# A change to a kernel

A Trainium2 kernel in raw Bass. Each change is traced through the code before it is run; then its result is given, and at the end why.

## The inputs

From the reference program:

~~~python
D_MODEL = 1024
BATCH = 1
SEQ = 256
DEPTH = 1
PLE_DIM = 256
HEAD_DIM = 64
A_Q_HEADS = 8
A_KV_HEADS = 2
A_GROUP = A_Q_HEADS // A_KV_HEADS
A_WINDOW = 128
B_HEADS = 8
B_PATTERNS = ((128, 1), (512, 4), (2048, 16))
N_HEADS_TOTAL = A_Q_HEADS + B_HEADS
A_Q = A_Q_HEADS * HEAD_DIM
A_KV = A_KV_HEADS * HEAD_DIM
B_W = B_HEADS * HEAD_DIM
D_IN = A_Q + 2 * A_KV + 3 * B_W
D_MIX = A_Q + B_W
D_FF = 2816
NUM_BUCKETS = 32
MAX_DISTANCE = 2048
BLOCK = 128
EPS = 1e-6
NEG_INF = -1e30
DEPTH_2 = 2
CTX_LEN = 256
GRID_W = 64
N_HEADS = 8
N_KV_HEADS = 2
KV_GROUP = N_HEADS // N_KV_HEADS
HEAD_DIM_2 = 128
ATTN_WIDTH = N_HEADS * HEAD_DIM_2
KV_WIDTH = N_KV_HEADS * HEAD_DIM_2
ROPE_AXIS_DIM = HEAD_DIM_2 // 2
ROPE_THETA = 10000.0
Q_BLOCK = 128
HYENA_WIDTH = D_MODEL // 2
HYENA_PROJ = 3 * HYENA_WIDTH
SHORT_CONV = 3
FILTER_EMB = 33
FILTER_BANDS = (FILTER_EMB - 1) // 2
FILTER_HIDDEN = 64
FILTER_OUT_GAIN = 0.05
DECAY_TARGET = 1e-2
FAST_DECAY_PCT = 0.3
SLOW_DECAY_PCT = 1.5
def setup_inputs(seed=0):
    out = dict(first_inputs(seed))
    for name, value in second_inputs(seed + 1).items():
        if name != "x":
            out[name + "_2"] = value
    return out
def setup_inputs(seed=0):
    import zlib
    import numpy as np
    out = dict(_drawn_inputs(seed))
    spreads = {}
    factors = {'sinks': 8.0,
     'ffn2_post_g': 3.675,
     'ple_pre_g': 4.846,
     'ctx_2': 3.844,
     'b_mod_2': 4.042,
     'q_norm_2': 8.0,
     'k_norm_2': 8.0,
     'conv_b_2': 8.0,
     'filt_freq_2': 3.848}
    for name, (base, spread) in spreads.items():
        noise = np.random.default_rng([zlib.crc32(name.encode()), seed]).standard_normal(out[name].shape)
        drawn = base * np.exp(spread * noise) if base else spread * noise
        out[name] = jnp.asarray(drawn.astype(out[name].dtype))
    for name, factor in factors.items():
        out[name] = (out[name] * factor).astype(out[name].dtype)
    return out
~~~

## The kernel

This version passes the check below. Parts that the changes do not touch are left out, as marked.

~~~python
from contextlib import ExitStack
import numpy as np
import concourse.bass as bass
from concourse import mybir
F32 = mybir.dt.float32
F32R = mybir.dt.float32r
ALU = mybir.AluOpType
ACT = mybir.ActivationFunctionType
AX = mybir.AxisListType
P = 128
D = 1024
KT = D // P
TX = 256
TB = 2 * TX
DFF = 2816
FT = DFF // P
EPS = 1e-6
CH = 2048
RING = 3
AHEAD = 2
# ... lines 21 to 57 left out
    col = np.tile(np.arange(64, dtype=np.float32), TX // 64)
# ... lines 59 to 63 left out
    lin = np.linspace(0.0, 1.0, TX, dtype=np.float32)[:, None]
# ... lines 65 to 90 left out
    at, used = {}, []
# ... lines 92 to 107 left out
FIRST, TOTAL = {}, 0
for _name, _n in STAGES:
    FIRST[_name] = TOTAL
# ... lines 111 to 114 left out
OUT_BANK = ((4, 7), (5, 0))
# ... lines 116 to 125 stand in the diff
FILTER_LOADS = 16 * 11
SWAP = [p ^ 1 for p in range(32)]
HY_FIRST = (("hy", 4), ("hy", 6), ("hy", 8), ("hy", 10))
# ... lines 129 to 135 stand in the diff
X_SHARED = (3, 5, 7)
# ... lines 137 to 146 left out
LATER_RING = 4
# ... lines 148 to 169 left out
def lin(i, step, const):
    return const if i is None else i * step + const
# ... lines 172 to 185 left out
def two_blocks_kernel(nc, d):
    with ExitStack() as ctx:
        sems = {}
        def S(name):
            if name not in sems:
                sems[name] = ctx.enter_context(nc.semaphore(name))
            return sems[name]
        K = 1024
# ... lines 194 to 196 left out
        def at(name, shape, off, dt=F32):
            assert off + 4 * int(np.prod(shape[1:])) <= slab, name
            return nc.alloc_sbuf_tensor_at(name, shape, dt, offset=base + off)
        X = at("X", [P, KT, TB], 0)
# ... lines 201 to 206 left out
        AHI2, ALO2 = AHL2[:, 0, :, :], AHL2[:, 1, :, :]
# ... lines 208 to 219 left out
        A = 144 * K
# ... lines 221 to 226 left out
        LRAW = [at(f"LRAW{n}", [P, 4, TX], off * K) for n, off in enumerate((120, 124, 128, 188))]
        LACC = [at(f"LACC{n}", [P, 4, TX], off * K) for n, off in enumerate((132, 136, 140, 176, 180, 184))]
        MROW1 = at("MROW1", [P, 512], 200 * K)
        SQ1, SQ2 = at("SQ1", [P, KT, TX], A), at("SQ2", [P, KT, TB], A)
# ... lines 231 to 251 left out
        FWS = [at("FWS0", [P, 2, HW], A + 44 * K), at("FWS1", [P, 2, HW], 136 * K)]
        HBR = [at("HBR0", [1, HW], 138 * K), at("HBR1", [1, HW], 140 * K)]
        ZF = [at("ZF0", [FH + FE, P], A + 31 * K), at("ZF1", [FH + FE, P], 136 * K)]
        FW = [[at(f"FW{l}{i}", [P, FH], off + 256 * i) for i in range(3)] for l, off in enumerate((129 * K, 137 * K))]
# ... lines 256 to 261 stand in the diff
        A2HI, A2LO = at("A2HI", [P, KT, TB], A + 16 * K, F32R), at("A2LO", [P, KT, TB], A + 32 * K, F32R)
        MG = at("MG", [P, KT, TB], A)
        YF, OUTS = at("YF", [P, KT, TX], A + 16 * K), at("OUTS", [P, 2, D], A + 24 * K)
        GU = at("GU", [P, RING, 2, TX], 192 * K)
        SIL = at("SIL", [P, RING, TB], 192 * K)
# ... lines 267 to 269 left out
        RT = at("RT", [P, TB], 200 * K)
        QROOT = RT[:, TX:TX + P]
        ODD = at("ODD", [P, 2, P], 200 * K)
        PAR = at("PAR", [P, 4, P], 202 * K)
# ... lines 274 to 281 left out
        MOD = sm("MOD", [P, 2, 48, 2])
        GM = sm("GM", [P, 2, 2, 8, 2])
        HG = sm("HG", [P, 2, 8])
        SC = sm("SC", [P, 4 + 8 * 32])
        STD, RC = sm("STD", [P, 32]), sm("RC", [P, 32])
        NM, SMX, RS = sm("NM", [P, 2, 8]), sm("SMX", [P, 2, 8]), sm("RS", [P, 2, 8])
# ... lines 288 to 290 left out
        PS = ctx.enter_context(nc.psum_tensor("PS", [P, 8, 512], F32))
# ... lines 292 to 298 left out
        def over_tiles(ap, n):
            return ap.unsqueeze(1).broadcast_to([P, n, ap.shape[1]])
# ... lines 301 to 319 left out
            return [ring2(j, n)[:, t, :] for t in range(2)]
# ... lines 321 to 326 stand in the diff
            before = max(c for c in range(q) if WIN_BANK[c] == WIN_BANK[q])
# ... lines 328 to 343 left out
        def acc_ready(eng, stage, inst, m, n):
# ... lines 345 to 348 left out
            else:
                eng.wait_ge(S("pe_done"), FIRST[stage] + FT // 2)
        def stat_row(n_norm, t):
            return PS[:, STAT_BANK[n_norm], 0:P * t]
        def rms_row(n_norm):
            return RT[:, 0:TX] if n_norm in COPIED else PS[:, ROW_BANK[n_norm], 0:TX]
        def grouped(n_norm, t):
# ... lines 356 to 362 stand in the diff
                eng.wait_ge(S("mod_used"), MAIN)
            else:
                eng.wait_ge(S("pe_done"), FIRST["mix0"])
# ... lines 366 to 387 left out
        def _(sp):
            def load(i, c, src, dst, half=lambda ap, t: ap[:, t * (ap.shape[1] // 2):(t + 1) * (ap.shape[1] // 2), :]):
                if c >= RING:
                    sp.wait_ge(S("lo_done"), lin(i, 3, split_parts(c - RING)))
                if c < HALVED:
                    for part, sem in enumerate((f"raw{c}", f"raw_end{c}")):
                        ks = slice(KT // 2 * part, KT // 2 * part + KT // 2)
# ... lines 395 to 399 left out
            def cols(w, n_first, k=KT, width=2 * P):
# ... lines 401 to 531 left out
        def _(pool):
# ... lines 533 to 556 left out
            def tap_weights(layer):
                pool.wait_ge(S(("filter", "late")[layer]), FILTER_LOADS)
                for r, op in enumerate((ALU.add, ALU.subtract)):
                    pool.tensor_tensor(FWS[layer][:, r, :], FW4[layer][:, 0:HW], FW4[layer][:, HW:2 * HW], op).then_inc(S("f_w"), 1)
            def x_update(u, ks=range(KT)):
# ... lines 562 to 567 stand in the diff
                    pool.tensor_tensor(SQ2[:, k, TX:TB], X[:, k, TX:TB], RT[:, TX:TB], ALU.mult).then_inc(S("xrc"), 1)
# ... lines 569 to 571 left out
            for h in range(2):
                pool.dma_start(KS[64 - 64 * h:128 - 64 * h, :], Z[64 * h:64 * h + 64, 4, :]).then_inc(S("ks"), 16)
# ... lines 574 to 580 left out
            x_update(2)
# ... lines 582 to 587 stand in the diff
                    front = HY[:, 8:12, TX * g:TX * g + P]
                    back = HY[:, 8:12, TX * g + P:TX * g + TX][:, :, ::-1]
                    for r, op in enumerate((ALU.add, ALU.subtract)):
# ... lines 591 to 608 left out
        def _(act):
            def split_w(i, c):
                if c >= TOTAL:
                    return
                act.wait_ge(S(f"raw{c % RING}"), lin(i, 32, 32 * (c // RING + 1)))
                if c >= RING:
                    act.wait_ge(S("pe_done"), lin(i, 3, c - RING + 1))
                act.activation(WHI[:, c % RING, :], RAW[:, c % RING, :], ACT.Copy).then_inc(S("hi_done"), 1)
# ... lines 617 to 644 left out
            def norm_std(n_norm, t):
                act.wait_ge(S("n_ss"), n_norm + 1)
                if n_norm in ROW_BANK:
                    act.activation(grouped(n_norm, t), PS[:, STAT_BANK[n_norm], 0:32 * t], ACT.Sqrt, scale=1.0 / D, bias=EPSC[:, 0:1])\
                       .then_inc(S("n_std"), 1)
                else:
                    act.activation(RT[:, 0:P * t], stat_row(n_norm, t), ACT.Sqrt, scale=1.0 / D, bias=EPSC[:, 0:1])\
                       .then_inc(S("n_std"), 1)
# ... lines 653 to 655 left out
            def context_row(n_norm):
                act.wait_ge(S("n_bcc"), CTX_DONE[n_norm])
                act.activation(RT[:, TX:TB], PS[:, CTX_BANK[n_norm], 0:TX], ACT.Copy).then_inc(S("n_rtc"), 1)
# ... lines 659 to 816 left out
            def mod_tile(first, k, v):
                return MOD[:, layer, first + k, v:v + 1]
# ... lines 819 to 824 left out
            def modulated(n_norm, inst, which, shift, t, ready, squared=0):
                n = P * t
                squares(lambda k: X[:, k, 0:n], lambda k: SQ2[:, k, 0:n], ready, range(squared, KT))
                norm_std(n_norm, t)
                for k in range(KT):
                    act.wait_ge(S("xm"), KT * inst + k + 1)
                    act.activation(AHI2[:, k, 0:TX], SQ2[:, k, 0:TX], ACT.Identity, bias=mod_tile(shift, k, 0))\
                       .then_inc(S("act_hi"), 1)
                    if t == 4 and k == 1:
                        context_row(n_norm)
                if t == 4 and layer == 0:
                    ctx_modulated(inst, which, shift)
            def ctx_modulated(inst, which, shift, ks=range(KT)):
                for k in ks:
                    act.wait_ge(S("xrc"), KT * inst + k + 1)
                    act.activation(SQ2[:, k, TX:TB], SQ2[:, k, TX:TB], ACT.Identity,
                                   scale=GM[:, layer, which, k, 1:2], bias=mod_tile(shift, k, 1)).then_inc(S("xmc"), 1)
# ... lines 842 to 847 stand in the diff
            for layer in range(2):
                nt = TB if layer == 0 else TX
                y_done = 4 if layer == 0 else 6
                if layer == 0:
# ... lines 852 to 858 stand in the diff
                    act.wait_ge(S("h_ss"), 6 * layer + pair + 1)
                    act.wait_ge(S("qkv_ev"), 6 * layer + pair + 2)
                    q2 = QKV[:, 2 * pair:2 * pair + 2, 0:nt]
                    act.activation(HSQ[:, :, 0:nt], q2, ACT.Square).then_inc(S("h_sq"), 1)
                    act.activation(q2, q2, ACT.Identity, scale=par("q_norm_2", layer)).then_inc(S("h_gain"), 1)
# ... lines 864 to 872 stand in the diff
                    act.wait_ge(S("y_tr"), sum(GROUPS[:layer]) + g + 1)
                    act.activation(VTT[g][:, :, :], PS[:, 4:6, :], ACT.Copy).then_inc(S("y_vt"), 1)
                def odd_part(y):
                    act.wait_ge(S("y_inv"), 4 * layer + y + 1)
                    act.activation(ODD[:, :, :], PS[:, 6, TX:TB].rearrange("p (m n) -> p m n", m=2), ACT.Copy).then_inc(S("y_odd"), 1)
# ... lines 878 to 881 left out
                def gated_hi():
                    act.wait_ge(S("y_h"), y_done)
                    for m in range(HT):
                        act.activation(HHI[:, m, 0:nt], HY[:, 8 + m, 0:nt], ACT.Copy).then_inc(S("hh_hi"), 1)
# ... lines 886 to 911 left out
                def exps(u):
# ... lines 913 to 915 left out
                    for t in range(2):
                        src = PS[:, 2 * s + t, :] if grp == 0 else PS[:, 2 * s, TX * t:TX * t + TX]
                        n = TB if grp == 0 else TX
                        col = h * tq + 2 * grp + t
                        act.activation(PB[:, s, t, 0:n], src, ACT.Exp, scale=RC[:, col:col + 1],
                                       bias=NM[:, s, t:t + 1], accum_out=SMX[:, s, t:t + 1]).then_inc(S("b_ex"), 1)
                for q, (kind, m0) in enumerate(WIN[layer]):
                    c = FIRST[f"win{layer}"] + q
# ... lines 924 to 930 stand in the diff
                        spectrum_out(0, 2)
# ... lines 932 to 951 left out
                    act.wait_ge(S("pe_done"), c + 1)
                    if kind == "hy":
                        hyena_tiles(q, m0)
                    else:
                        act.activation(QKV[:, m0:m0 + 2, 0:win_n(layer, q)], win_out(layer, q), ACT.Copy).then_inc(S("qkv_ev"), 1)
                    if q == KEYS[layer]:
                        act.wait_ge(S("qkv_ev"), 6 * layer + 1)
                        act.activation(key_squares(layer), QKV[:, 8:10, :].rearrange("p a (b n) -> p (a b) n", n=TX), ACT.Square)\
                           .then_inc(S("h_sq"), 1)
# ... lines 961 to 967 stand in the diff
# ... lines 968 to 1030 left out
                if layer == 1:
                    act.activation(A2HI[:, :, TX:WIDE], MOD[:, 1, 24:32, 0:1].broadcast_to([P, KT, 2]), ACT.Copy).then_inc(S("act_hi"), 1)
# ... lines 1033 to 1035 left out
                if layer == 1:
# ... lines 1037 to 1041 left out
                        out_squares([k])
                    split_w(None, FIRST["gu1"] + AHEAD)
                    norm_std(11, 2)
                    for k in range(KT):
                        act.wait_ge(S("xm"), KT * 3 + k + 1)
                        act.activation(AHI2[:, k, 0:TX], SQ2[:, k, 0:TX], ACT.Identity, bias=mod_tile(24, k, 0)).then_inc(S("act_hi"), 1)
                        if k == 4:
                            split_w(None, FIRST["gu1"] + AHEAD + 1)
                else:
                    modulated(9, 1, 1, 24, t, updated, 4)
                inst = 2 + layer
                def silus2(i, j, c):
# ... lines 1054 to 1062 left out
                    act.wait_ge(S("pe_done"), lin(i, 3, c + 1))
                    if j >= RING:
                        act.wait_ge(S("h"), lin(i, 3, FT * inst + j - RING + 1))
# ... lines 1066 to 1077 stand in the diff
                            spectrum_out(1, ct)
# ... lines 1079 to 1081 left out
            squares(lambda k: X[:, k, 0:TX], lambda k: SQ1[:, k, :], lambda k: act.wait_ge(S("xd"), 2 * KT + k + 1))
            act.wait_ge(S("n_ss"), 13)
            act.activation(STD[:, 0:2], PS[:, 6, 0:2], ACT.Sqrt, scale=1.0 / D, bias=EPSC[:, 0:1]).then_inc(S("n_std"), 1)
# ... lines 1085 to 1090 left out
        def _(dve):
            def split_w(i, c):
                if c >= TOTAL:
                    return
                dve.wait_ge(S("hi_done"), lin(i, 3, split_parts(c)))
                dve.tensor_tensor(WLO[:, c % RING, :], RAW[:, c % RING, :], WHI[:, c % RING, :].bitcast(F32), ALU.subtract)\
                   .then_inc(S("lo_done"), 1)
# ... lines 1098 to 1109 left out
            def mod_sums(rows, layer, r):
                g, row, _ = PAR_AT["b_mod_2"]
                bias = PAR[:, g, row + 48 * layer:row + 48 * layer + 48].rearrange("p (r b c) -> p r b c", r=3, b=4)
# ... lines 1113 to 1123 left out
            def later_sums(j):
                for i in range(3 * (j - LATER_AT), 3 * (j - LATER_AT) + 3):
# ... lines 1126 to 1131 left out
                    for v, a in enumerate(later_accs(i)):
                        raw, col = LRAW[i % LATER_RING][:, :, :], SC[:, 4 + 32 * k + v:4 + 32 * k + v + 1]
# ... lines 1134 to 1189 left out
            def norm_row(n_norm, t, between=None):
                dve.wait_ge(S("n_std"), n_norm + 1)
                if n_norm in ROW_BANK:
                    dve.reciprocal(grouped_half(n_norm, 0), grouped_half(n_norm, 0)).then_inc(S("n_rt"), 1)
                    if t == 4:
                        dve.reciprocal(grouped_half(n_norm, 1), grouped_half(n_norm, 1)).then_inc(S("n_rt2"), 1)
                    if between:
                        between()
                    dve.wait_ge(S("n_bc"), ROWS_DONE[n_norm])
                    if n_norm in COPIED:
                        dve.tensor_copy(RT[:, 0:TX], PS[:, ROW_BANK[n_norm], 0:TX]).then_inc(S("n_copy"), 1)
                        dve.wait_ge(S("n_copy"), COPIED.index(n_norm) + 1)
                    return
                dve.reciprocal(RT[:, 0:P * t], RT[:, 0:P * t]).then_inc(S("n_rt"), 1)
                dve.wait_ge(S("n_rt"), n_norm + 1)
# ... lines 1205 to 1275 left out
                    dve.tensor_tensor(GU[:, j % RING, :, :], ringw(j)[:, :, 0:TX], GU[:, j % RING, :, :], ALU.add).then_inc(S("gu_sum"), 1)
# ... lines 1277 to 1429 left out
            def modulated(n_norm, inst, a_inst, which, shift, t, extra=0, between=None):
                halves = t // 2
                norm_row(n_norm, t, between)
                def low(k):
                    dve.wait_ge(S("act_hi"), KT * a_inst + extra + k + 1)
                    dve.scalar_tensor_tensor(out=ALO2[:, k, 0:TX], in0=SQ2[:, k, 0:TX], scalar=MOD[:, layer, shift + k, 0:1],
                                             in1=AHI2[:, k, 0:TX].bitcast(F32), op0=ALU.add, op1=ALU.subtract)\
                       .then_inc(S("act_lo"), 1)
                for k in range(KT):
                    dve.scalar_tensor_tensor(out=SQ2[:, k, 0:TX], in0=X[:, k, 0:TX], scalar=GM[:, layer, which, k, 0:1],
                                             in1=rms_row(n_norm), op0=ALU.mult, op1=ALU.mult).then_inc(S("xm"), 1)
                    if k >= 2:
                        low(k - 2)
                low(KT - 2)
# ... lines 1444 to 1457 stand in the diff
                def keys():
                    dve.wait_ge(S("h_krow"), layer + 1)
                    for kv in range(2):
                        dve.scalar_tensor_tensor(out=QKV[:, 8 + kv, :], in0=QKV[:, 8 + kv, :], scalar=par("k_norm_2", layer),
                                                 in1=key_bank(layer, kv), op0=ALU.mult, op1=ALU.mult).then_inc(S("h_kn"), 1)
                def turned_round(r):
# ... lines 1464 to 1471 left out
                    dve.tensor_tensor(BR[:, :, :], BR[:, :, :], over_tiles(ROPE[:, 1, :], 2), ALU.mult).then_inc(S("h_sin"), 1)
# ... lines 1473 to 1481 left out
# ... lines 1482 to 1490 stand in the diff
                        dve.wait_ge(S("hy_taps"), turn + 1)
                        dve.scalar_tensor_tensor(out=y3[:, :, 0:TX - 1], in0=u3[:, :, 1:TX],
                                                 scalar=par("conv_w_2", 36 * layer + 24 + m), in1=y3[:, :, 0:TX - 1],
                                                 op0=ALU.mult, op1=ALU.add).then_inc(S("hy_taps"), 1)
                        if m >= 8:
                            dve.wait_ge(S("hy_taps"), turn + 2)
                            dve.tensor_tensor(HY[:, m, 0:nt], HY[:, m, 0:nt], HY[:, m - 4, 0:nt], ALU.mult).then_inc(S("hy_v"), 1)
# ... lines 1498 to 1552 left out
                def maxima(u):
# ... lines 1554 to 1559 left out
                    col = h * tq + 2 * grp
                    dve.tensor_tensor(NM[:, s, 0:2], NM[:, s, 2:4], RC[:, col:col + 2], ALU.mult).then_inc(S("b_nm"), 1)
# ... lines 1562 to 1570 left out
                def attended(u):
                    grp, h = units[u]
# ... lines 1573 to 1579 stand in the diff
                            key_roots()
                        elif q == 6:
# ... lines 1582 to 1595 left out
                        elif q == 10:
                            turned_round(2)
                            keys_lo()
                            summed(2)
# ... lines 1600 to 1606 stand in the diff
                            spectra(1)
                            key_roots()
                        elif q == 8:
# ... lines 1610 to 1698 left out
                def gated_update(src, m, gate, sem):
                    for v in range(nt // TX):
                        g = slice(TX * v, TX * v + TX)
                        dve.scalar_tensor_tensor(out=X[:, m, g], in0=src[:, g], scalar=MOD[:, layer, gate + m, v:v + 1],
# ... lines 1703 to 1713 stand in the diff
                for j in range(4):
                    c = FIRST[f"out{layer}"] + j
                    split_w(None, c + AHEAD)
                    for t in range(2):
                        if j == 3 and t == 0:
                            dve.wait_ge(S("out_half"), layer + 1)
                        else:
                            dve.wait_ge(S("pe_done"), c + 1)
# ... lines 1722 to 1725 left out
                dve.wait_ge(S("xo"), xo_now)
# ... lines 1727 to 1733 stand in the diff
                    dve.tensor_copy(STD[:, 16 + 2 * j:18 + 2 * j], ringw(j)[:, :, TX])
                    dve.tensor_tensor(SIL[:, j, :].rearrange("p (t n) -> p t n", t=2), ringw(j)[:, :, 0:TX], over_tiles(RT[:, 0:TX], 2), ALU.mult)\
                       .then_inc(S("gu_sum"), 1)
# ... lines 1737 to 1739 left out
                    dve.scalar_tensor_tensor(out=HB2[:, j, 0:TX], in0=SIL[:, j, TX:TB], scalar=STD[:, 17 + 2 * j:18 + 2 * j],
                                             in1=SIL[:, j, 0:TX], op0=ALU.add, op1=ALU.mult).then_inc(S("h"), 1)
                def hidden2(i, j, c):
# ... lines 1743 to 1748 left out
                    if layer == 1 and i is None and j < UNNORMED:
                        unnormed(j)
# ... lines 1751 to 1757 stand in the diff
                    other = ring2(j, nt)[:, 1:2, :] if layer == 0 else SIL[:, j % RING:j % RING + 1, TX:TB]
                    dve.tensor_tensor(HB2[:, bass.ds(lin(i, 3, j), 1), 0:nt], SIL[:, j % RING:j % RING + 1, 0:nt], other, ALU.mult)\
# ... lines 1760 to 1765 left out
                    later_columns()
# ... lines 1767 to 1781 stand in the diff
            dve.wait_ge(S("out_tr"), 2)
            for a in range(2):
                dve.tensor_scalar(OUTS[:, 0, 512 * a:512 * a + 512], PS[:, OUT_BANK[0][a], :], STD[:, 2:3], None, ALU.mult)\
                   .then_inc(S("out_ev0"), 1)
        @block.tensor
        def _(pe):
# ... lines 1788 to 1796 left out
            def by_columns(i, c, outs, hi, lo, n, k_tiles=KT, width=2 * P, ready=None, between=None):
                chunk_ready(i, c)
                if ready:
                    one_bank = n == TX and len(outs) == 2
                    for k in range(k_tiles):
                        ready(k)
                        for t, out in enumerate(outs):
                            last = product(out, *weights(c, t, k, width), hi[:, k, 0:n], lo[:, k, 0:n],
                                           k == 0 and not (one_bank and t), k == k_tiles - 1, shared=True)
                    last.then_inc(S("pe_done"), 1)
                    return
                for t, out in enumerate(outs):
                    for k in range(k_tiles):
                        last = product(out, *weights(c, t, k, width), hi[:, k, 0:n], lo[:, k, 0:n], k == 0, k == k_tiles - 1)
                    if between and t == 0:
                        between(last)
                last.then_inc(S("pe_done"), 1)
# ... lines 1814 to 1911 left out
            def spare(bank, count):
                for _ in range(count):
                    pe.matmul(PS[:, bank, 0:TX], IDENT[:, :], ONES[:, :].unsqueeze(1).broadcast_to([P, 2, P]), start=True, stop=True)
# ... lines 1915 to 1939 left out
            def n_stat(n_norm):
                return 4 if n_norm in (8, 9, 10) else 2
            def norm_sums(n_norm, t, src, ks=range(KT)):
                for k in ks:
                    pe.wait_ge(S("n_sq"), KT * n_norm + k + 1)
                    v = t // 2
                    for g in range(4):
                        tokens = src[:, k, 0:P * t].rearrange("p (v g n) -> p g v n", v=v, g=4)[:, g, :, :]
                        out = PS[32 * g:32 * g + 32, STAT_BANK[n_norm], 0:64 * v].rearrange("p (v n) -> p v n", v=v)
# ... lines 1949 to 1956 stand in the diff
                        pe.wait_ge(S("n_rt2"), CTX_DONE[n_norm])
                    bank = CTX_BANK[n_norm] if v else ROW_BANK[n_norm]
                    for g in range(4):
                        last = pe.matmul(PS[:, bank, 64 * g:64 * g + 64], IDENT[:, 32 * g:32 * g + 1].broadcast_to([P, P]),
                                         grouped_half(n_norm, v), start=True, stop=True)
                    last.then_inc(S("n_bcc" if v else "n_bc"), 1)
# ... lines 1963 to 1965 left out
            def wait_k(sem, before):
                return lambda k: pe.wait_ge(S(sem), before + k + 1)
# ... lines 1968 to 2180 left out
            for j in range(4):
# ... lines 2182 to 2188 left out
                by_columns(None, FIRST["ple_gate"] + j, [out[:, 0, :], out[:, 1, :]], AHI1, ALO1, TX,
                           ready=wait_k("act_lo", 4 * KT) if j == 0 else None, between=norms)
# ... lines 2191 to 2197 left out
            for layer in range(2):
                nt = TB if layer == 0 else TX
                if layer == 0:
# ... lines 2201 to 2203 left out
                    spare(0, 3)
                    norm_sums(8, 4, SQ2, range(5, KT))
                    spectrum_tile(3, range(1))
# ... lines 2207 to 2219 stand in the diff
                    pe.wait_ge(S("hy_taps"), 24 * layer + 16)
                    for kv in range(2):
# ... lines 2222 to 2234 left out
                def query_sums(pair):
                    pe.wait_ge(S("h_sq"), 5 * layer + pair + 2)
                    for h in (2 * pair, 2 * pair + 1):
                        for t in range(tq):
# ... lines 2239 to 2242 left out
                            else:
                                col = TX + (h - 6) * tq + t
# ... lines 2245 to 2351 left out
                for q, (kind, m0) in enumerate(WIN[layer]):
                    c, n = FIRST[f"win{layer}"] + q, win_n(layer, q)
                    out = win_out(layer, q)
                    outs = [out[:, 0, :], out[:, 1, :]]
                    if layer == 0 and q == 1:
                        pe.wait_ge(S("s_ev"), 4)
                    if 4 <= q <= 10:
                        bank_free(pe, layer, q)
                    if q == 11:
# ... lines 2361 to 2371 stand in the diff
                def values_turned():
# ... lines 2373 to 2407 left out
                hyena_tiles(0, (3,)).then_inc(S("pe_done"), 1)
# ... lines 2409 to 2412 left out
                hyena_tiles(1, range(2, 4)).then_inc(S("pe_done"), 1)
# ... lines 2414 to 2436 left out
                for j in range(4):
# ... lines 2438 to 2446 left out
                    by_columns(None, FIRST[f"out{layer}"] + j, out_tiles(j, nt), AHI2, ALO2, nt,
                               ready=wait_k("mg_lo", KT * layer) if j == 0 else None, between=first_tile if j == 3 else None)
# ... lines 2449 to 2455 left out
                def gained_ready(k):
                    if k == 3:
# ... lines 2458 to 2464 stand in the diff
                    if layer == 1 and i is None and j < UNNORMED:
                        if j == 0:
                            pe.wait_ge(S("xo"), 2 * KT + 6)
                        by_columns(i, c, [ringw(j)[:, t, 0:WIDE] for t in range(2)], A2HI, A2LO, WIDE, ready=gained_ready if j == 0 else None)
# ... lines 2469 to 2475 stand in the diff
                        pe.wait_ge(S("h"), lin(i, 3, FT * inst + j - RING + 1))
                    out = ring2(j, nt)
                    outs = [out[:, 0, :], out[:, 1, :]]
                    if i is None and j == 0 and layer == 0:
                        by_halves(c, outs, AHI2, ALO2, ("act_lo", 6 * KT), ("ctx_lo", KT))
                    else:
                        by_columns(i, c, outs, AHI2, ALO2, nt,
                                   ready=wait_k("act_lo", KT * (6 + 2 * layer)) if i is None and j == 0 else None)
# ... lines 2484 to 2515 left out
~~~

## The check

Each version is built for the chip and then run in the instruction-level simulator with its race detector on. The run must end, and the outputs must be finite and agree with the reference within bounds. A version can fail by a data race, a semaphore race, a deadlock, NaN or inf, wrong values, a read of memory that it has not written, or a refusal by the build. The simulator fills memory that was never written with NaN and refuses most reads of bytes that still belong to an earlier tile. The race detector takes semaphore waits and drains, with what follows from them, as order. Queue order serves between TensorE's matmuls and transposes, except in the row-tile case below; on another engine it does not order a compute instruction's write after an earlier compute instruction's read, whatever the distance. It also counts as data races, when nothing orders them, two engines on one PSUM bank and 32-partition quadrant, reads included; two matmuls from different row tiles of one tiling mode into one bank and quadrant; and two Pool instructions in which different Q7 cores both read or both write the same 16 partitions, the cores being counted from each operand's start partition. A wait on an engine's compute instruction covers its earlier compute instructions. Most reads of SBUF or PSUM bytes last written under another tensor's name are refused, padding included.

## Change 1, to the kernel above

~~~diff
--- before.py
+++ after.py
@@ -116,10 +116,11 @@
 CTX_BANK = {8: 5, 9: 7, 10: 7}
 CTX_DONE = {8: 1, 9: 2, 10: 3}
 ROWS_DONE = {n: i + 1 for i, n in enumerate(ROW_BANK)}
-COPIED = (1, 5, 11)
+COPIED = (1, 5, 10, 11)
 UNNORMED = 2
 WIDE = TX + 2
-NORMED_AT = 9 * KT + 1
+WIN_AT, GU_AT, NORMED_AT = 7 * KT, 8 * KT + 1, 9 * KT + 2
+UNROOTED = 2
 MIX_BANK = (6, 0, 6, 0)
 SCORE_BANK = (0, 3, 0, 0)
 MODC = 24
@@ -129,7 +130,7 @@
 HY_GATE = (("hy", 0), ("hy", 2))
 QUERIES = (("q", 0), ("q", 2), ("q", 4), ("q", 6))
 WIN = (HY_FIRST + (("kv", 8),) + HY_GATE + QUERIES + (("kv", 10),),
-       HY_FIRST + HY_GATE + (("kv", 8),) + QUERIES + (("kv", 10),))
+       (HY_FIRST[1], HY_FIRST[0]) + HY_FIRST[2:] + HY_GATE + (("kv", 8),) + QUERIES + (("kv", 10),))
 WIN_BANK = (0, 2, 4, 6, 0, 2, 0, 2, 0, 2, 0, 4)
 HY_TURN = [{c: n for n, c in enumerate(c for c, (kind, _) in enumerate(w) if kind == "hy")} for w in WIN]
 KEYS = (4, 6)
@@ -256,6 +257,7 @@
         FU = [at("FU0", [P, 4, P], A + 24 * K), at("FU1", [P, 4, P], 132 * K)]
         HA = [at("HA0", [P, 3, P], A + 28 * K), at("HA1", [P, 3, P], 128 * K)]
         HY = at("HY", [P, 12, TB], A + 24 * K)
+        GXHI, GXLO = (at(n, [P, KT, WIDE], A + 16 * K + 4 * KT * WIDE * i, F32R) for i, n in enumerate(("GXHI", "GXLO")))
         YS = at("YS", [P, 2, CTILES, TX], A + 32 * K)
         VTT = [at("VTT0", [P, 2, HW], 128 * K), at("VTT1", [P, 2, HW], 140 * K)]
         UD = at("UD", [P, 2, 2, HT, P], A + 24 * K)
@@ -321,6 +323,8 @@
         def win_out(layer, c):
             b = WIN_BANK[c]
             return PS[:, b:b + 2, :] if win_n(layer, c) == TB else PS[:, b, :].rearrange("p (t n) -> p t n", t=2)
+        def unrooted_out(q):
+            return (PS[:, 2:4, :], PS[:, 1:6:4, :])[q]
         def win_n(layer, c):
             return TB if layer == 0 or WIN[layer][c][0] == "kv" else TX
         def bank_free(eng, layer, q):
@@ -356,7 +360,7 @@
             a = TX if n_norm in COPIED else 0
             return RT[:, a:a + 32 * t]
         def grouped_half(n_norm, v):
-            a = TX if n_norm in COPIED else 64 * v
+            a = (TX if n_norm in COPIED else 0) + 64 * v
             return RT[:, a:a + 64]
         def filter_tables(eng, layer):
             if layer == 0:
@@ -562,6 +566,10 @@
                 for k in ks:
                     pool.wait_ge(S("xt"), KT * u + k + 1)
                     pool.tensor_tensor(X[:, k, 0:TX], X[:, k, 0:TX], TU[:, k, :], ALU.add).then_inc(S("xu"), 1)
+            def x_over_rms():
+                pool.wait_ge(S("n_copy"), COPIED.index(10) + 1)
+                for k in range(KT):
+                    pool.tensor_tensor(SQ2[:, k, 0:TX], X[:, k, 0:TX], RT[:, 0:TX], ALU.mult).then_inc(S("xrc"), 1)
             def ctx_over_rms(inst):
                 pool.wait_ge(S("n_rtc"), inst + 1)
                 for k in range(KT):
@@ -582,6 +590,8 @@
             add_squares(3, 6)
             x_update(3, [k for k in range(KT) if k not in X_SHARED])
             for layer in range(2):
+                if layer == 1:
+                    x_over_rms()
                 ctx_over_rms(2 * layer)
                 pool.wait_ge(S("hy_v"), HT * (layer + 1))
                 for g in range(GROUPS[layer]):
@@ -842,6 +852,9 @@
                     if k > ks[0]:
                         ctx_hi(inst, k - 1)
                 ctx_hi(inst, ks[-1])
+            def x_hi(k):
+                act.wait_ge(S("xmc"), 2 * KT + k + 1)
+                act.activation(AHI2[:, k, 0:TX], SQ2[:, k, 0:TX], ACT.Copy).then_inc(S("ctx_hi"), 1)
             def ctx_hi(inst, k):
                 act.wait_ge(S("xmc"), KT * inst + k + 1)
                 act.activation(AHI2[:, k, TX:TB], SQ2[:, k, TX:TB], ACT.Copy).then_inc(S("ctx_hi"), 1)
@@ -852,7 +865,25 @@
                     modulated(8, 0, 0, 0, 4, lambda k: (embedding_added(k), act.wait_ge(S("c_ev"), 4)))
                 else:
                     root_table()
-                    modulated(10, 2, 0, 0, 4, lambda k: act.wait_ge(S("xd"), 2 * (k + 1)))
+                    for k in range(KT):
+                        act.wait_ge(S("xd"), 2 * (k + 1))
+                        if k == 0:
+                            act.activation(GXHI[:, :, TX:WIDE], MOD[:, 1, 0:8, 0:1].broadcast_to([P, KT, 2]), ACT.Copy)\
+                               .then_inc(S("act_hi"), 1)
+                        act.activation(GXHI[:, k, 0:TX], X[:, k, 0:TX], ACT.Identity, scale=GM[:, 1, 0, k, 0:1]).then_inc(S("act_hi"), 1)
+                        act.activation(SQ2[:, k, :], X[:, k, :], ACT.Square).then_inc(S("n_sq"), 1)
+                    split_w(None, FIRST["win1"] + AHEAD)
+                    norm_std(10, 4)
+                    for k in range(KT):
+                        act.wait_ge(S("xrc"), 2 * KT + k + 1)
+                        act.activation(SQ2[:, k, 0:TX], SQ2[:, k, 0:TX], ACT.Identity, scale=GM[:, 1, 0, k, 0:1], bias=mod_tile(0, k, 0))\
+                           .then_inc(S("xmc"), 1)
+                        if k:
+                            x_hi(k - 1)
+                        if k == 4:
+                            split_w(None, FIRST["win1"] + AHEAD + 1)
+                    x_hi(KT - 1)
+                    context_row(10)
                 def query_pair(pair):
                     if pair == 0 and layer == 0:
                         act.wait_ge(S("h_kn"), 2)
@@ -864,9 +895,17 @@
                 def hyena_tiles(q, m0):
                     if layer == 0 and m0 < HT:
                         act.wait_ge(S("y_tr"), 2)
+                    src = win_out(layer, q)
+                    if layer == 1 and q < UNROOTED:
+                        src = SIL[:, q, :].rearrange("p (t n) -> p t n", t=2)
+                        act.wait_ge(S("gu_sum"), 2 * FT + q + 1)
+                        for t in range(2):
+                            col = 20 + 2 * q + t
+                            act.activation(src[:, t, :], src[:, t, :], ACT.Identity, bias=STD[:, col:col + 1]).then_inc(S("gu_lo"), 1)
+                        act.wait_ge(S("gu_lo"), 2 * FT + 2 * q + 2)
                     for t in range(2):
                         m = m0 + t
-                        act.activation(HY[:, m, 0:nt], win_out(layer, q)[:, t, :], ACT.Identity,
+                        act.activation(HY[:, m, 0:nt], src[:, t, :], ACT.Identity,
                                        scale=par("conv_w_2", 36 * layer + 12 + m), bias=par("conv_b_2", 12 * layer + m))\
                            .then_inc(S("hy_mid"), 1)
                 def turned_out(g):
@@ -924,7 +963,8 @@
                     if layer == 1 and q == 11:
                         early_roots()
                         queries_hi(1)
-                    split_w(None, c + AHEAD)
+                    if layer == 0 or q >= UNROOTED:
+                        split_w(None, c + AHEAD)
                     if q == 9 and layer == 0 or q == 10 and layer == 1:
                         keys_hi()
                     if layer == 0 and q == 0:
@@ -961,7 +1001,7 @@
                     if kind == "q":
                         query_pair(m0 // 2)
                     if layer == 1 and q in (1, 2):
-                        ctx_modulated(2, 0, 0, range(4 * q - 4, 4 * q))
+                        ctx_modulated(3, 0, 0, range(4 * q - 4, 4 * q))
                 for u, (grp, h) in enumerate(units):
                     if u and u + 1 < len(units):
                         exps(u + 1)
@@ -1066,12 +1106,12 @@
                     if layer == 0:
                         act.activation(SIL[:, j % RING, 0:nt], ring2(j, nt)[:, 0, :], ACT.Silu).then_inc(S("sil"), 1)
                     elif unnormed:
-                        act.wait_ge(S("gu_sum"), 2 * FT + j + 1)
+                        act.wait_ge(S("gu_sum"), 2 * FT + UNROOTED + j + 1)
                         act.activation(SIL[:, j, 0:TX], SIL[:, j, 0:TX], ACT.Silu, bias=STD[:, 16 + 2 * j:17 + 2 * j]).then_inc(S("sil"), 1)
                     else:
                         act.activation(SIL[:, j % RING, :].rearrange("p (t n) -> p t n", t=2), ringw(j)[:, :, TX:TB], ACT.Copy)\
                            .then_inc(S("gu_lo"), 1)
-                        act.wait_ge(S("gu_sum"), lin(i, 3, 2 * FT + j + 1))
+                        act.wait_ge(S("gu_sum"), lin(i, 3, 2 * FT + UNROOTED + j + 1))
                         act.activation(SIL[:, j % RING, 0:TX], SIL[:, j % RING, 0:TX], ACT.Silu).then_inc(S("sil"), 1)
                     if layer == 0 and i is None and j < 3:
                         for ct in ((0, 1), (2,), (3,))[j]:
@@ -1444,14 +1484,26 @@
                 low(KT - 1)
                 if halves == 2 and layer == 0:
                     ctx_low(inst)
-            def ctx_low(inst, ks=range(KT)):
+            def ctx_low(inst, ks=range(KT), cols=slice(TX, TB)):
                 for k in ks:
                     dve.wait_ge(S("ctx_hi"), KT * inst + k + 1)
-                    dve.tensor_tensor(ALO2[:, k, TX:TB], SQ2[:, k, TX:TB], AHI2[:, k, TX:TB].bitcast(F32), ALU.subtract)\
+                    dve.tensor_tensor(ALO2[:, k, cols], SQ2[:, k, cols], AHI2[:, k, cols].bitcast(F32), ALU.subtract)\
                        .then_inc(S("ctx_lo"), 1)
             for layer in range(2):
                 nt = TB if layer == 0 else TX
-                modulated(8 + 2 * layer, 2 * layer, 5 + 2 * layer, 0, 0, 4)
+                def unrooted(q):
+                    dve.wait_ge(S("pe_done"), FIRST["win1"] + q + 1)
+                    dve.tensor_copy(STD[:, 20 + 2 * q:22 + 2 * q], unrooted_out(q)[:, :, TX])
+                    dve.tensor_tensor(SIL[:, q, :].rearrange("p (t n) -> p t n", t=2), unrooted_out(q)[:, :, 0:TX], over_tiles(RT[:, 0:TX], 2),
+                                      ALU.mult).then_inc(S("gu_sum"), 1)
+                if layer == 0:
+                    modulated(8, 0, 5, 0, 0, 4)
+                else:
+                    norm_row(10, 4, lambda: split_w(None, FIRST["win1"] + AHEAD))
+                    ctx_low(2, range(4), slice(0, TX))
+                    unrooted(0)
+                    ctx_low(2, range(4, KT), slice(0, TX))
+                    split_w(None, FIRST["win1"] + AHEAD + 1)
                 def key_roots():
                     dve.wait_ge(S("h_std"), 3 * layer + 1)
                     dve.reciprocal(key_root(layer), key_root(layer)).then_inc(S("h_kr"), 1)
@@ -1482,9 +1534,10 @@
                 def tapped(q, m0):
                     n = HY_TURN[layer][q]
                     dve.wait_ge(S("hy_mid"), 12 * layer + 2 * n + 2)
+                    src = SIL[:, q, :].rearrange("p (t n) -> p t n", t=2) if layer == 1 and q < UNROOTED else win_out(layer, q)
                     for t in range(2):
                         m, turn = m0 + t, 24 * layer + 4 * n + 2 * t
-                        u3 = win_out(layer, q)[:, t, :].rearrange("p (g n) -> p g n", n=TX)
+                        u3 = src[:, t, :].rearrange("p (g n) -> p g n", n=TX)
                         y3 = HY[:, m, 0:nt].rearrange("p (g n) -> p g n", n=TX)
                         dve.scalar_tensor_tensor(out=y3[:, :, 1:TX], in0=u3[:, :, 0:TX - 1], scalar=par("conv_w_2", 36 * layer + m),
                                                  in1=y3[:, :, 1:TX], op0=ALU.mult, op1=ALU.add).then_inc(S("hy_taps"), 1)
@@ -1573,7 +1626,9 @@
                     dve.wait_ge(S("b_pv"), u0 + u + 1)
                     dve.tensor_copy(QKV[:, h, TX * grp:TX * grp + TX], PS[:, 6 + u % 2, 0:TX]).then_inc(S("b_o"), 1)
                 for q, (kind, m0) in enumerate(WIN[layer]):
-                    if q != 11:
+                    if layer == 1 and q == 1:
+                        unrooted(1)
+                    if q != 11 and (layer == 0 or q >= UNROOTED):
                         split_w(None, FIRST[f"win{layer}"] + q + AHEAD)
                     if layer == 0:
                         if q == 5:
@@ -1600,7 +1655,7 @@
                             convolved(3)
                     else:
                         if q in (1, 2):
-                            ctx_low(2, range(4 * q - 4, 4 * q))
+                            ctx_low(3, range(4 * q - 4, 4 * q))
                         elif q == 6:
                             spectra(0)
                         elif q == 7:
@@ -1703,11 +1758,11 @@
                                                  in1=X[:, m, g], op0=ALU.mult, op1=ALU.add).then_inc(S(sem), 1)
                 def gained_low(ks):
                     if ks[0] == 0:
-                        dve.wait_ge(S("act_hi"), 8 * KT + 1)
+                        dve.wait_ge(S("act_hi"), GU_AT + 1)
                         dve.tensor_tensor(A2LO[:, :, TX:WIDE], MOD[:, 1, 24:32, 0:1].broadcast_to([P, KT, 2]),
                                           A2HI[:, :, TX:WIDE].bitcast(F32), ALU.subtract).then_inc(S("act_lo"), 1)
                     for k in ks:
-                        dve.wait_ge(S("act_hi"), 8 * KT + 1 + k + 1)
+                        dve.wait_ge(S("act_hi"), GU_AT + 1 + k + 1)
                         dve.scalar_tensor_tensor(out=A2LO[:, k, 0:TX], in0=X[:, k, 0:TX], scalar=GM[:, 1, 1, k, 0:1],
                                                  in1=A2HI[:, k, 0:TX].bitcast(F32), op0=ALU.mult, op1=ALU.subtract)\
                            .then_inc(S("act_lo"), 1)
@@ -1727,7 +1782,7 @@
                 if layer == 0:
                     modulated(9, 1, 6, 1, 24, 4)
                 else:
-                    modulated(11, 3, 9, 1, 24, 2, extra=1, between=lambda: split_w(None, FIRST["gu1"] + AHEAD))
+                    modulated(11, 3, 9, 1, 24, 2, extra=2, between=lambda: split_w(None, FIRST["gu1"] + AHEAD))
                 inst = 2 + layer
                 def unnormed(j):
                     dve.wait_ge(S("pe_done"), FIRST["gu1"] + j + 1)
@@ -1751,7 +1806,7 @@
                         return
                     split_w(i, c + AHEAD)
                     if layer == 1:
-                        dve.wait_ge(S("gu_lo"), lin(i, 3, 2 * FT + j + 1 - UNNORMED))
+                        dve.wait_ge(S("gu_lo"), lin(i, 3, 2 * FT + 2 * UNROOTED + j + 1 - UNNORMED))
                         both = SIL[:, j % RING, :].rearrange("p (t n) -> p t n", t=2)
                         dve.tensor_tensor(both, ringw(j)[:, :, 0:TX], both, ALU.add).then_inc(S("gu_sum"), 1)
                     dve.wait_ge(S("sil"), lin(i, 3, FT * inst + j + 1))
@@ -1767,15 +1822,27 @@
                 else:
                     steps(dve, f"gu{layer}", hidden2, tail=1)
                 down(f"dn{layer}", inst, HB2, SHI2, SLO2, nt)
+                def scaled_low(k):
+                    if k == 0:
+                        dve.wait_ge(S("act_hi"), WIN_AT + 1)
+                        dve.tensor_tensor(GXLO[:, :, TX:WIDE], MOD[:, 1, 0:8, 0:1].broadcast_to([P, KT, 2]),
+                                          GXHI[:, :, TX:WIDE].bitcast(F32), ALU.subtract).then_inc(S("act_lo"), 1)
+                    dve.wait_ge(S("act_hi"), WIN_AT + 1 + k + 1)
+                    dve.scalar_tensor_tensor(out=GXLO[:, k, 0:TX], in0=X[:, k, 0:TX], scalar=GM[:, 1, 0, k, 0:1],
+                                             in1=GXHI[:, k, 0:TX].bitcast(F32), op0=ALU.mult, op1=ALU.subtract).then_inc(S("act_lo"), 1)
                 for m in range(KT):
                     acc_ready(dve, f"dn{layer}", inst, m, nt)
                     gated_update(acc(m, nt), m, 40, "xd")
+                    if layer == 0 and m:
+                        scaled_low(m - 1)
                     if layer == 1 and m % 2:
                         for k in (m - 1, m):
                             dve.wait_ge(S("xd"), 2 * KT + k + 1)
                             dve.tensor_scalar(YF[:, k, :], X[:, k, 0:TX], par("norm_final_2", k), None, ALU.mult).then_inc(S("yf"), 1)
                     if layer == 0 and m == 1:
                         split_w(None, FIRST["win1"] + AHEAD - 1)
+                if layer == 0:
+                    scaled_low(KT - 1)
             dve.wait_ge(S("n_std"), 13)
             dve.reciprocal(STD[:, 2:4], STD[:, 0:2]).then_inc(S("n_rt"), 1)
             dve.wait_ge(S("n_rt"), 13)
@@ -1949,8 +2016,8 @@
                         last = pe.matmul(out, ONES[:, 0:32], tokens, start=k == 0, stop=k == KT - 1)
                     if k == KT - 1:
                         last.then_inc(S("n_ss"), 1)
-            def norm_rows(n_norm):
-                for v in range(n_stat(n_norm) // 2):
+            def norm_rows(n_norm, vs=None):
+                for v in vs or range(n_stat(n_norm) // 2):
                     if v == 0:
                         pe.wait_ge(S("n_rt"), n_norm + 1)
                     else:
@@ -2207,13 +2274,13 @@
                     norm_rows(8)
                     spectrum_tile(3, range(1, 2))
                 else:
-                    norm_sums(10, 4, SQ2, range(6, KT - 1))
-                    pe.wait_ge(S("xd"), 4)
-                    spare(1, 2)
-                    norm_sums(10, 4, SQ2, range(KT - 1, KT))
-                    spare(1, 2)
-                    norm_rows(10)
-                    spare(1, 2)
+                    pe.wait_ge(S("xd"), 8)
+                def scaled_ready(k):
+                    if k == 3:
+                        norm_sums(10, 4, SQ2, range(6, KT))
+                    if k == 6:
+                        norm_rows(10, [0])
+                    pe.wait_ge(S("act_lo"), WIN_AT + 1 + k + 1)
                 tq = nt // P
                 def key_sums():
                     pe.wait_ge(S("h_sq"), 5 * layer + 1)
@@ -2361,11 +2428,16 @@
                         pe.wait_ge(S("y_mul"), (24, 36)[layer])
                         pe.wait_ge(S("h_kn"), 2 * layer + 2)
                     if layer == 1 and q == KEYS[1]:
-                        pe.wait_ge(S("ctx_lo"), 3 * KT)
+                        pe.wait_ge(S("ctx_lo"), 4 * KT)
                     if q == 0 and layer == 0:
                         by_halves(c, outs, AHI2, ALO2, ("act_lo", 5 * KT), ("ctx_lo", 0))
-                    elif q == 0:
-                        by_columns(None, c, outs, AHI2, ALO2, n, ready=wait_k("act_lo", KT * (5 + 2 * layer)))
+                    elif layer == 1 and q < UNROOTED:
+                        outs = [unrooted_out(q)[:, t, 0:WIDE] for t in range(2)]
+                        by_columns(None, c, outs, GXHI, GXLO, WIDE, ready=scaled_ready if q == 0 else None)
+                        if q == 0:
+                            norm_rows(10, [1])
+                    elif layer == 1 and q == UNROOTED:
+                        by_columns(None, c, outs, AHI2, ALO2, n, ready=wait_k("ctx_lo", 2 * KT))
                     else:
                         by_columns(None, c, outs, AHI2, ALO2, n, between=lambda last: within(q))
                     behind(q)
@@ -2458,7 +2530,7 @@
                         norm_sums(11, 2, SQ2, range(4, KT))
                     if k == 5:
                         norm_rows(11)
-                    pe.wait_ge(S("act_lo"), 8 * KT + 1 + k + 1)
+                    pe.wait_ge(S("act_lo"), GU_AT + 1 + k + 1)
                 def gate_up2(i, j, c):
                     if layer == 0 and i is None and j == 2:
                         pe.wait_ge(S("s_ev"), 6)
@@ -2469,7 +2541,7 @@
                         return
                     if layer == 1:
                         if j >= RING:
-                            pe.wait_ge(S("gu_sum"), lin(i, 3, 2 * FT + j - RING + 1))
+                            pe.wait_ge(S("gu_sum"), lin(i, 3, 2 * FT + UNROOTED + j - RING + 1))
                         by_pairs(i, c, ringw(j), AHL2, ready=wait_k("act_lo", NORMED_AT) if i is None and j == UNNORMED else None)
                         return
                     if j >= RING:
~~~

### Trace

1. Hunks in order.
   - COPIED gains norm 10. WIN_AT=56, GU_AT=65, NORMED_AT=74, UNROOTED=2. Layer 1's WIN starts with tiles 6,7 and then 4,5.
   - GXHI and GXLO: new SBUF from A+16K.
   - unrooted_out: banks 2,3 and then 1,5. grouped_half: offset TX+64v.
   - Pool: x_over_rms (n_copy, xrc). ACT: x_hi, a new layer-1 prologue (GXHI, SQ2, n_sq, xmc, ctx_hi), hyena_tiles through SIL and STD 20..23 (gu_lo), split_w moved, ctx_modulated inst 3, gu_sum bases.
   - DVE: ctx_low columns, unrooted, tapped source, split_w moved, ctx_low(3), gained_low bases, extra=2, gu_lo base, scaled_low.
   - PE: norm_rows subsets, scaled_ready, windows 0..2 of layer 1, ctx_lo 4*KT, GU_AT, gu_sum base.

2. SBUF placement. A is 147456 bytes. GXHI is 163840..172096 (8*258*4=8256 bytes) and GXLO 172096..180352. HY starts at 172032 with 2048 bytes per tile, so tile 4 starts at 180224 and GXLO runs 128 bytes into it. Does an early HY write hit GXLO while PE still reads it? Window 0 now writes tiles 6 and 7, from 184320 up. Window 1 writes tiles 4 and 5 only after `act.wait_ge(S("pe_done"), c + 1)`, which follows the last GXLO read. That is the reason for the swap. Tiles 0..3 come at q=4,5. Pool's writes within 172032..180224 come after `hy_v`, which needs q=2 and 3. SQ2 ends at 163840 and does not overlap.

3. What held 160K..176K before? GXHI is written after xd 2, GXLO after act_hi. The homes of HB2, SHI2 and SLO2 are left out. YF takes 160..168K at the same point of layer 1's down stage, so that half is free of staging; the upper half cannot be proved from print. HB2's reads feed the splits, which precede the final matmuls.

4. act_hi and act_lo. Both stand at 56 before win1. ACT adds one for the shift columns (57), then k gives 58+k. scaled_low waits `WIN_AT + 1` and then `WIN_AT + 1 + k + 1`, which match. PE waits act_lo 58+k. The end is 65=GU_AT. A2 adds 9, giving 74=NORMED_AT. `modulated(11, 3, 9, 1, 24, 2, extra=2` waits 72+2+k+1=75+k. Consistent.

5. Does DVE read its own fresh X unsafely in scaled_low? X[:,k] is written with xd. ACT waits `xd` 2(k+1) before GXHI[k], and DVE waits that act_hi, so completion is ordered. For k=0 the call comes at m=1; k=7 follows the loop. ACT's tile k needs only `xd` 2(k+1), which DVE gives before scaled_low(k), so no cycle arises here.

6. xrc, xmc, ctx_hi and ctx_lo. Layer 0 leaves 16 in each (inst 0 and 1). x_over_rms raises xrc to 24; ACT waits 17+k. xmc and ctx_hi go to 24, and ctx_low(2) waits 17+k. The context part then uses inst 3: xrc 25..32, ctx_lo up to 32, and PE waits `4 * KT` at KEYS[1]. Window 2 waits ctx_lo 17+k. n_rtc for ctx_over_rms(2) is 3, which context_row(10) supplies.

7. Norm 10 chain. ACT's sqrt writes RT[256:384], and the reciprocals take 256:320 and 320:384. PE reads half 0 at k=6 of window 0, after `n_rt` 11. DVE waits n_bc and copies to RT[0:256]; n_copy is 3, as index(10)+1. Pool waits 3; norm 11 becomes 4 through index. May context_row overwrite RT[256:512] while PE reads half 1? It waits n_bcc 3, raised by those matmuls. ODD shares RT[0:256] but belongs to the later inverse transform. SQ2's squares are overwritten by Pool only after n_copy, which follows n_ss.

8. Deadlock across the prologue. At k=3 PE runs norm_sums 6,7, needing n_sq from ACT after xd 16; DVE gets there because scaled_low needs only ACT's earlier tiles. ACT's split_w(win1+2) waits the end of dn0, and DVE's between waits hi_done, issued before norm_std. ACT's split_w(win1+3) at k=4 waits window 0 done. Window 0 needs act_lo, n_ss and n_rt, none behind that split. DVE does ctx_low 0..3 (ACT reaches x_hi(3) at k=4, before the split), unrooted(0), ctx_low 4..7, then the split. No cycle.

9. Window 0 and 1 exchange. unrooted(0) raises gu_sum to 45; ACT waits 2*22+0+1=45, adds the bias twice (gu_lo 46) and waits 46. For q=1: gu_sum 46, gu_lo 48. DVE runs unrooted(1), then ctx_low(3, 0..3); ACT supplies those after hyena_tiles(1), which needs only gu_sum 46. No cycle. Later, unnormed j=0 gives 47=2*FT+2+1. The first normed j=2 waits gu_lo 44+4+1=49. PE at j=3 waits gu_sum 47. All agree.

10. PSUM. Window 0 writes banks 2,3 after xd 8, that is m=0..3; acc(m) is left out, but the old spare(1,2) after xd 4 fits bank m. Window 1 writes banks 1,5, all updates being finished by n_rt. Does another reader sit there? STAT_BANK[10] and ROW_BANK[10] are left out. DVE's row copy is not ordered before window 1, so a row bank of 5 would race. Bank 1 is unlikely: the old spare(1,2) followed norm_rows(10) while DVE read the row. The odd pair (1,5) beside (2,3) leaves 0, 4, 6 and 7 for statistics, row and context. Window 2's bank 4 waits ctx_lo, after the copy.

11. Bank reuse. Window 4 takes bank 0. Window 5 takes bank 2 after bank_free for q=1, whose taps follow unrooted(0) and unrooted(1). Window 6 (kv, banks 0,1) follows that on PE. Each 258-column fp32 output is 1032 bytes, inside one bank; `one_bank` is false, so each bank gets its own start. As the Trainium skill's PSUM page says, a first matmul clears bits of its own bank only, so interleaved stat and row matmuls in other banks do no harm.

12. Values. Output columns are W·(gX), times rms, plus column 256 = W·shift. ACT adds it before scale and conv bias, and the taps read the same SIL. STD 20..23 lies beside 16..19 of the other path. The tensor_copy into STD precedes the gu_sum instruction, so a wait on it covers both. Operands are legal: VectorE takes one PSUM tensor input in each, and Pool touches SBUF only. SIL slots 0,1 (192..196K) are last used by gu0; later overlays at that address are left out.

13. Weighing. Every printed count closes and no cycle appears. The riskiest new access is GXLO under HY tile 4, closed by the pe_done wait before window 1's HY write with the swapped order. What remains is the hidden bank of norm 10's row and the hidden staging homes. The forecast is a pass.

Verdict before the run: it passes the check (chance of passing: 80 in 100).

### Result

The version deadlocked.

~~~text
DeadlockException: Deadlock detected!
simulate(): machine quiescent with 57 timeline(s) still parked — deadlock:
  core 0 I-15486: parked on SemWait { wait: SyncWait { sync_type: semaphore, id: 228, ant_name: Some("act_lo"), wait_mode: sem_ge_imm, wait_value: Some(75), wait_reg: None }, receive_overhead_ns: 29 }
  core 0 I-15507:
~~~

## Trying a fix

The shown line, before the message is cut, is a wait for `act_lo` 75. That is PE's `wait_k("act_lo", NORMED_AT)` at chunk j = `UNNORMED`, k = 0: 74 + 0 + 1. The count stands at 74, and the next increment is DVE's `low(0)` in `modulated(11, ...)`, which waits for `act_hi` 75. ACT gives that only after `xm` reaches `KT * 3 + k + 1` = 25. Layer 0 leaves `xm` at 16. The change removed the call `modulated(10, 2, ...)` on DVE, and with it eight `xm` increments, so norm 11 can bring `xm` only to 24; DVE stops after three, at 19. A repair has to number norm 11 as the third group of eight. Extra increments would signal no work, so ACT's wait is corrected. The other printed `xm` wait, in ACT's `modulated`, serves only instances 0 and 1.

~~~diff
--- before.py
+++ after.py
@@ -1084,5 +1084,5 @@
                     norm_std(11, 2)
                     for k in range(KT):
-                        act.wait_ge(S("xm"), KT * 3 + k + 1)
+                        act.wait_ge(S("xm"), KT * 2 + k + 1)
                         act.activation(AHI2[:, k, 0:TX], SQ2[:, k, 0:TX], ACT.Identity, bias=mod_tile(24, k, 0)).then_inc(S("act_hi"), 1)
                         if k == 4:
~~~

ACT now waits for `xm` 17 to 24, exactly the eight writes of `SQ2` in norm 11. Its first tile raises `act_hi` to 75, DVE's `low(0)` raises `act_lo` to 75, and PE goes on. No allocation or increment changes. The remaining risk is a fault behind the deadlock: values at the end, the gate and up counts, or a race over left-out homes and banks. The printed counts close, so a pass is more likely. Chance of passing: 77 in 100.

The patched version passed the check.

The run confirms the recount: with `KT * 2 + k + 1` the deadlock is gone, and no second fault shows in the check. The patched version was not run on a chip. The patch cures the fault, adds no order and gives up no part of the change. DVE's call `modulated(11, 3, ...)` still passes the old number 3; only the layer 0 context path reads it, so renumbering it would be tidying.

## Why change 1 failed

An absolute wait on a shared count is right only while the increments issued before its own group still add up to the base that it assumes. In the printed code only the DVE function `modulated` increments `xm`, eight per call. Before the change, its call for norm 10 supplied `xm` 17 to 24 and so protected norm 11's `KT * 3 + k + 1`. By the printed code, no instruction of the changed version can supply 25, so a chip would hang too (not run there).

The trace in hindsight. No step visited `xm`. Step 1 omitted the loss of its eight increments when `modulated(8 + 2 * layer, ...)` became a call for layer 0 only. Step 4 computed 75+k for the DVE wait and wrote "Consistent" without reading the printed wait before the activation that has to supply that count. Step 8 looked for a cycle only in the window prologue, and step 9 stopped at PE's `gu_sum` wait although the `act_lo` wait stands beside it. Step 13's "Every printed count closes and no cycle appears" was therefore false.

Step 10 left norm 10's row bank open. The patched version keeps banks 1 and 5 for window 1 and passes with the race detector on.

To carry over. When a change adds or removes a call of a function that increments semaphores, list every semaphore in that function and recount each later absolute wait on them, on every engine, including waits that the diff leaves untouched.
